# A change to a kernel

A Trainium2 kernel in raw Bass. Each change is traced through the code before it is run; then its result is given, and at the end why.

## The inputs

From the reference program:

~~~python
D_MODEL = 1024
BATCH = 1
SEQ = 1024
DEPTH = 2
CHUNK = 64
Q_BLOCK = 128
EPS = 1e-6
A_HEADS = D_MODEL // 128
A_HEAD_DIM = 64
A_V_DIM = 2 * A_HEAD_DIM
B_HEAD_DIM = 64
B_Q_HEADS = D_MODEL // B_HEAD_DIM
B_KV_HEADS = 4
B_GROUP = B_Q_HEADS // B_KV_HEADS
WINDOW = 128
WINDOW_CHUNKS = WINDOW // CHUNK
D_FF = 4 * D_MODEL
N_A = (DEPTH + 1) // 2
N_B = DEPTH - N_A
kernel_name = "yoco_diffattn_swa_sink_alibi_trunk"
_drawn_inputs = setup_inputs
def setup_inputs(seed: int = 0) -> dict:
    key = jax.random.key(seed)
    ks = jax.random.split(key, 24)
    f32 = jnp.float32
    res_scale = (2.0 * DEPTH) ** -0.5
    def nrm(k, shape, scale):
        return jax.random.normal(k, shape, f32) * scale
    def gain(k, shape):
        return 1.0 + 0.05 * jax.random.normal(k, shape, f32)
    a_qkv_out = 2 * A_HEADS * 2 * A_HEAD_DIM + A_HEADS * A_V_DIM
    return {
        "x": jax.random.normal(ks[0], (BATCH, SEQ, D_MODEL), f32),
        "attn_norm_g": gain(ks[1], (DEPTH, D_MODEL)),
        "mlp_norm_g": gain(ks[2], (DEPTH, D_MODEL)),
        "a_w_qkv": nrm(ks[3], (N_A, D_MODEL, a_qkv_out), D_MODEL ** -0.5),
        "a_q_norm_g": gain(ks[4], (N_A, A_HEAD_DIM)),
        "a_k_norm_g": gain(ks[5], (N_A, A_HEAD_DIM)),
        "a_lambda_q1": nrm(ks[6], (N_A, A_HEAD_DIM), 0.1),
        "a_lambda_k1": nrm(ks[7], (N_A, A_HEAD_DIM), 0.1),
        "a_lambda_q2": nrm(ks[8], (N_A, A_HEAD_DIM), 0.1),
        "a_lambda_k2": nrm(ks[9], (N_A, A_HEAD_DIM), 0.1),
        "a_subln_g": gain(ks[10], (N_A, A_V_DIM)),
        "a_w_o": nrm(ks[11], (N_A, A_HEADS * A_V_DIM, D_MODEL), (A_HEADS * A_V_DIM) ** -0.5 * res_scale),
        "kv_norm_g": gain(ks[12], (D_MODEL,)),
        "w_kv": nrm(ks[13], (D_MODEL, 2 * B_KV_HEADS * B_HEAD_DIM), D_MODEL ** -0.5),
        "kv_k_norm_g": gain(ks[14], (B_HEAD_DIM,)),
        "b_w_q": nrm(ks[15], (N_B, D_MODEL, B_Q_HEADS * B_HEAD_DIM), D_MODEL ** -0.5),
        "b_q_norm_g": gain(ks[16], (N_B, B_HEAD_DIM)),
        "b_sinks": nrm(ks[17], (N_B, B_Q_HEADS), 1.0),
        "b_w_o": nrm(ks[18], (N_B, B_Q_HEADS * B_HEAD_DIM, D_MODEL), (B_Q_HEADS * B_HEAD_DIM) ** -0.5 * res_scale),
        "mlp_w_up": nrm(ks[19], (DEPTH, D_MODEL, D_FF), D_MODEL ** -0.5),
        "mlp_w_down": nrm(ks[20], (DEPTH, D_FF, D_MODEL), D_FF ** -0.5 * res_scale),
    }
def setup_inputs(seed=0):
    import zlib
    import numpy as np
    out = dict(_drawn_inputs(seed))
    spreads = {}
    factors = {'a_q_norm_g': 3.183,
     'a_k_norm_g': 2.784,
     'a_lambda_q1': 5.37,
     'a_lambda_k2': 8.0,
     'kv_norm_g': 7.11,
     'kv_k_norm_g': 8.0,
     'b_q_norm_g': 8.0,
     'b_sinks': 8.0}
    for name, (base, spread) in spreads.items():
        noise = np.random.default_rng([zlib.crc32(name.encode()), seed]).standard_normal(out[name].shape)
        drawn = base * np.exp(spread * noise) if base else spread * noise
        out[name] = __import__('jax').numpy.asarray(drawn.astype(out[name].dtype))
    for name, factor in factors.items():
        out[name] = (out[name] * factor).astype(out[name].dtype)
    return out
~~~

## The kernel

This version passes the check below. Parts that the changes do not touch are left out, as marked.

~~~python
from contextlib import ExitStack
import concourse.bass as bass
import numpy as np
from concourse import mybir
ALU = mybir.AluOpType
ACT = mybir.ActivationFunctionType
F32 = mybir.dt.float32
F32R = mybir.dt.float32r
I32 = mybir.dt.int32
AX_X = mybir.AxisListType.X
P = 128
D = 1024
S = 1024
KC = D // P
NB = S // P
HALF = S // 2
NH = D // P
HD = 64
KVH = 4
GRP = D // HD // KVH
CH = 64
# ... lines 22 to 54 left out
                n += 1
    return uses, n
def plan_b(first0, first1, steps, has_lag):
# ... lines 58 to 66 stand in the diff
            for b in range(2):
                uses["k", b] = n[b]
                n[b] += 1
    return uses, n
# ... lines 71 to 85 left out
def refill_at(k):
    steps = (1, 2, 4, 5, 6, 7, 8, 8, 9, 10, 11, 11, 12, 13)
    return [(s, h) for s in range(SLICES) for h in range(14) if 7 * (NU + 4 * s - 1) + steps[h] == k]
def trunk(nc, io):
    ctx = ExitStack()
    with ctx:
        def sb(name, shape, dt=F32, scope=ctx):
            return scope.enter_context(nc.sbuf_tensor(name, shape, dt))
        def sem(name):
            return ctx.enter_context(nc.semaphore(name))
        ident = sb("ident", [P, P])
# ... lines 97 to 110 left out
        row_r = sb("row_r", [P, NB])
# ... lines 112 to 124 left out
        scope = ExitStack()
# ... lines 126 to 134 left out
        scope = ExitStack()
        x_tok = sb("x_tok", [P, NB, D], F32, scope)
        x_stage = [sb(f"x_stage{i}", [P, HALF], F32, scope) for i in range(4)]
        x_junk = sb("x_junk", [P, D], F32, scope)
# ... lines 139 to 145 stand in the diff
        scope = ExitStack()
        xop23 = sb("xop23", [P, 7, 2, 2, HALF], F32R, scope)
        st = [sb(f"st{i}", [P, 2, HALF], F32, scope) for i in range(2)]
        scope.close()
        scope = ExitStack()
        b_lo = sb("b_lo", [P, KC, S], F32R, scope)
        kraw = sb("kraw", [P, NB, 256], F32, scope)
        kn = sb("kn", [P, NB, 2, HD], F32, scope)
# ... lines 154 to 157 left out
        wTb_hi = sb("wTb_hi", [P, 2, HALF], F32R, scope)
        wTb_lo = sb("wTb_lo", [P, 2, HALF], F32R, scope)
# ... lines 160 to 162 left out
        scope = ExitStack()
# ... lines 164 to 177 left out
        nm_a = [sb(f"nm_a{i}", [P, 2], F32, scope) for i in range(2)]
        rcp_a = sb("rcp_a", [P, 1], F32, scope)
        coef_a = sb("coef_a", [P, 1], F32, scope)
# ... lines 181 to 194 stand in the diff
        rstd_k = sb("rstd_k", [P, NB, KVH], F32, scope)
        rstd_q = [sb(f"rstd_q{i}", [P, GRP], F32, scope) for i in range(4)]
        mx_b = sb("mx_b", [P, GRP], F32, scope)
        nm_b = [sb(f"nm_b{i}", [P, GRP], F32, scope) for i in range(2)]
        esin_b = [sb(f"esin_b{i}", [P, GRP], F32, scope) for i in range(2)]
        es_b = [sb(f"es_b{i}", [P, GRP], F32, scope) for i in range(2)]
# ... lines 201 to 207 stand in the diff
        skip_a = sb("skip_a", [P, 8 * S], F32, scope)
        p1s = [p1, sb("p1_last", [P, S], F32, scope)]
        scope.close()
        w_quad = [sb(f"w_quad{i}", [P, 2, 4, 256], F32) for i in range(2)]
        w_op = sb("w_op", [P, 7, 2, HALF], F32R)
# ... lines 213 to 217 left out
        oT = xT
        head_out = [oT[:, KC - 1, :].rearrange("p (b n) -> p b n", n=P), oraw[:, :, :]]
        score = [ctx.enter_context(nc.psum_tensor(f"score{i}", [P, 2 * HALF], F32)) for i in range(2)]
        proj = ctx.enter_context(nc.psum_tensor("proj", [P, HALF], F32))
        trb = [ctx.enter_context(nc.psum_tensor(f"trb{i}", [P, HALF], F32)) for i in range(2)]
        pv = ctx.enter_context(nc.psum_tensor("pv", [P, HALF], F32))
        bank = [[score[i][:, HALF * h:HALF * (h + 1)] for h in range(2)] for i in range(2)]
# ... lines 225 to 256 left out
        raw_in = [sem(f"raw_in{i}") for i in range(14)]
        xT_in = [sem(f"xT_in{i}") for i in range(KC)]
        y_added, x_kept, b_hi_done, b_split = sem("y_added"), sem("x_kept"), sem("b_hi_done"), sem("b_split")
# ... lines 260 to 272 stand in the diff
        block = ctx.enter_context(nc.Block())
        def chunk_of(t, c, half):
            cols = slice(HALF * half, HALF * (half + 1))
            if isinstance(c, int):
                return t[:, c, cols]
            return t[:, bass.ds(c, 1), cols].rearrange("p a n -> p (a n)")
        def one(t, c):
            return t[:, c:c + 1] if isinstance(c, int) else t[:, bass.ds(c, 1)]
# ... lines 281 to 292 left out
        def uses_a(h, attn, tail, qkv):
# ... lines 294 to 299 left out
            plan, _ = plan_a(k, attn, tail, qkv)
# ... lines 301 to 326 left out
        FINAL = ((0, 0, "P2"), (1, 1, "P5"), (1, 0, "P4"), (0, 1, "P3"))
        def rsqrt_guess(dve, out, vec, n):
            v, sh = vec[:, 0:n], chain_s[:, 0:n]
            dve.drain()
            dve.tensor_scalar(sh, v.bitcast(I32), 1, None, ALU.logical_shift_right)
            dve.drain()
            return dve.tensor_scalar(out.bitcast(I32), sh, -1.0, float(0x5F3759DF), ALU.mult, ALU.add)
        def rsqrt_steps(eng, out, vec, t, n):
            v, t, half_v = vec[:, 0:n], t[:, 0, 0:n], t[:, 1, 0:n]
            for i in range(3):
                if i:
                    eng.drain()
# ... lines 339 to 341 left out
                eng.drain()
                eng.tensor_tensor(t, t, half_v, ALU.mult)
                eng.drain()
                eng.tensor_scalar(t, t, 1.5, None, ALU.add)
                eng.drain()
                last = eng.tensor_tensor(out, out, t, ALU.mult)
            return last
        def pair_of(s, par):
            if s == 1:
                return par, slice(6 * P, 8 * P)
            return 1 - par, slice((s - 3) * P, (s - 1) * P)
        def proj_bank(n):
# ... lines 354 to 359 stand in the diff
        def uses_b(g, lag, proj_on, which):
# ... lines 361 to 367 stand in the diff
        @block.sync
        def _(sp):
            def col(dst, src, done):
                sp.dma_start(dst, src, allow_slow_non_contiguous=True).then_inc(done, 16)
# ... lines 372 to 386 left out
            def load_wa(hq, i):
                for t in range(3):
                    sp.dma_start(wa_raw[i][:, :, t, :],
                                 wqkv[:, 2 * i:2 * i + 2, t, bass.ds(hq * P, P)]).then_inc(wa_in[i], 16)
# ... lines 391 to 405 left out
            def segment(seg):
# ... lines 407 to 470 left out
                def store_out(m):
                    p, t = divmod(m, 4)
                    i, half, _ = FINAL[t]
# ... lines 474 to 547 left out
        def _(pool):
            pool.memset(ident[:, :], 0.0).then_inc(made, 1)
# ... lines 550 to 558 left out
            def neg_distance(dist, junk, n, base, masks):
                for t, sign in ((dist, 1), (junk, -1)):
                    pool.iota(t, [[-sign, n]], base=sign * base, channel_multiplier=sign,
                              allow_small_or_imprecise_dtypes=True)
                    pool.drain()
                    pool.affine_select(out=t, in_=t, compare_op=ALU.is_ge, fill=0.0, base=-sign * base,
                                       pattern=[[sign, n]], channel_multiplier=-sign)
                pool.drain()
                pool.tensor_tensor(dist, dist, junk, ALU.add)
                for rows, cols in masks:
                    pool.drain()
                    last = pool.memset(dist[rows, cols], MASK)
                return last
            neg_distance(dist_a[:, :], p0[1][:, :], S, S - P, [(slice(0, CH), slice(S - CH, S))]).then_inc(made3, 1)
            def split_early(seg):
                hi, lo = a_hi, a_lo
                for c in range(EARLY[seg]):
                    if seg == 0:
                        uses = uses_a(c + 1, True, True, True)
                        for i in range(2):
                            b, before, _ = uses["o", i]
                            pool.wait_ge(tr_free[b], before + 1)
                    else:
                        pool.wait_ge(ot_free, NB * (c // 2 + 1))
                    pool.tensor_copy(hi[:, c, :], oT[:, c, :])
                    pool.drain()
                    pool.tensor_tensor(lo[:, c, :], oT[:, c, :], hi[:, c, :].bitcast(F32), ALU.subtract)\
                        .then_inc(o_split, 1)
            def norm_steps(out, vec, n):
                rsqrt_steps(pool, out, vec, chain_p, n)
                pool.drain()
# ... lines 590 to 610 left out
            pool.tensor_tensor(o, o,
                               rstd_o[:, :].unsqueeze(2).to_broadcast([P, NB, P]), ALU.mult).then_inc(o_normed, 1)
            def segment(seg):
# ... lines 614 to 616 left out
                def add_square(square, half, before):
                    pool.wait_ge(ss_added, before)
                    sh = ss[:, HALF * half:HALF * (half + 1)]
                    pool.tensor_tensor(sh, sh, square, ALU.add).then_inc(ss_added, 1)
# ... lines 621 to 624 left out
                else:
                    pool.wait_ge(ot_free, 32)
# ... lines 627 to 686 left out
            neg_distance(dist_b[:, :], pb[0][:, 0, :], 256, P,
                         [(slice(0, CH), slice(256 - CH, 256)), (slice(CH, P), slice(0, P))])
            pool.drain()
            for i in range(2):
                pool.memset(pb[i][:, :, :], 0.0).then_inc(pz, 1)
            def q_norm(t, par):
                pool.wait_ge(rstdb, t + 2)
                pool.wait_ge(pb_free, t + 2 * NB + 1)
                norm_steps(rstd_q[par][:, :], chain_b[par], GRP)
# ... lines 696 to 702 stand in the diff
                    pool.wait_ge(rstdb, 1)
                    pool.wait_ge(pb_free, NB)
                    norm_steps(rstd_k[:, :, :].rearrange("p a b -> p (a b)"), chain_k, NB * KVH)
                for d in range(2):
                    pool.tensor_tensor(kn[:, :, d, :], kraw[:, :, bass.ds(g * HD, HD)],
                                       rstd_k[:, :, bass.ds(g, 1)].to_broadcast([P, NB, HD]), ALU.mult)\
                        .then_inc(kn_ready, 1)
                for s in range(NB):
                    if s == 1:
                        if lag:
                            pool.wait_ge(sb_max, g * NB)
                        for j in range(GRP):
                            pool.tensor_tensor(bias_b[:, j, :], dist_b[:, :],
# ... lines 716 to 724 stand in the diff
        @block.scalar
        def _(act):
            def copy(out, in_, scale=1.0):
                return nc.scalar.activation(out, in_, ACT.Copy, scale=scale)
            act.wait_ge(gain_in, 16)
            for n in range(2 * KC):
# ... lines 731 to 733 left out
                copy(a_hi[:, c, HALF * half:HALF * (half + 1)], ps, gains[:, 0, c:c + 1]).then_inc(x_hi_done, 1)
                if n >= 4:
                    act.wait_ge(x_stored[n % 4], 16 * (n // 4))
                copy(x_stage[n % 4][:, :], ps).then_inc(x_staged, 1)
            def split_panel(panel, use, slot):
# ... lines 739 to 741 left out
                copy(w_hi[slot], w_raw[slot]).then_inc(w_hi_done, 1)
# ... lines 743 to 757 left out
            def high_wT(uses, s):
                for i in range(2):
                    if ("lag", s, i) in uses:
                        b, _, n = uses["lag", s, i]
# ... lines 762 to 766 left out
            def high_pair(uses, h, s, par):
                b, _, n = uses["pair", s]
# ... lines 769 to 771 left out
                copy(kT_hi[kp][:, cols], trb[b][:, 256:512], one(k_gain, h if s == 1 else h + 1)).then_inc(pair_hi, 1)
# ... lines 773 to 789 left out
            def head(h, par, attn, tail, qkv, more):
                uses = uses_a(h, attn, tail, qkv)
                for s in range(NB):
# ... lines 793 to 805 left out
                    if qkv:
# ... lines 807 to 809 left out
                        rows = qkv_bank(h, s)
                        copy(v_parts[1 - par][:, s, 0, :], rows[:, 256:384], row_r[:, s:s + 1])
                        copy(qk2[:, s % 4, :], rows[:, 0:256]).then_inc(qkv_copied, 1)
                        if at_end and more:
                            wa_split(h + 2, 1, 4)
                        if squares and not at_end or s == 0 and tail:
                            act.drain()
# ... lines 817 to 829 left out
            def evac_o(uses, h):
                for i in range(2):
                    b, _, n = uses["o", i]
                    act.wait_ge(tr_ready, n + 1)
                    copy(chunk_of(oT, h, i), trb[b][:, :], gsub[:, 0:1]).then_inc(tr_free[b], 1)
# ... lines 835 to 848 left out
            for i in range(2):
                b, _, n = last_uses["lag", 0, i]
                act.wait_ge(tr_ready, n + 1)
                copy(wT_hi[:, 4 * i:4 * i + 4, :].rearrange("p a n -> p (a n)"), trb[b][:, :]).then_inc(wT_hi_done, 1)
            square_outputs(NH * 4, 1, NB - 2)
            evac_o(last_uses, NH - 1)
            def wb_split(job, gain):
# ... lines 856 to 858 left out
                for k in range(KC):
                    copy(wb_hi[:, k, :], wb_raw[:, k, :], gains[:, gain, k:k + 1]).then_inc(wb_hi_done, 1)
            def segment(seg):
# ... lines 862 to 865 left out
                def op_of_weights(k):
# ... lines 867 to 877 left out
                    copy(w_part(kind, 0).rearrange("p (k n) -> p k n", n=P), w_full(n, kind)).then_inc(wop_hi, 1)
                def unit_hi(u, slot):
# ... lines 880 to 889 left out
                    copy(x_part(slot, u, 0), quad[u % 2][:, slot, :]).then_inc(op_hi, 1)
# ... lines 891 to 901 left out
                for c in range(EARLY[seg], KC):
# ... lines 903 to 905 left out
                    else:
                        act.wait_ge(ot_free, 32)
                    copy(a_hi[:, c, :], oT[:, c, :]).then_inc(o_split_hi, 1)
# ... lines 909 to 931 left out
                def up_read(n, m):
# ... lines 933 to 941 left out
                    (relu(out, x_bank(n)) if m == 3 else copy(out, x_bank(n))).then_inc(u_copied, 1)
# ... lines 943 to 953 left out
                def refill_hi(s, h):
                    act.wait_ge(raw_in[h], 16 * (SLICES * seg + s + 1))
                    copy(refill_place(h, 0), refill_place(h, 1).bitcast(F32)).then_inc(op_hi, 1)
# ... lines 957 to 963 left out
                def last_hi(n, t):
# ... lines 965 to 968 left out
                    copy(b_hi[:, 2 * (n % 4) + i, cols], xT[:, 2 * (n % 4) + i, cols]).then_inc(b_hi_done, 1)
                def store_out(m):
# ... lines 971 to 973 left out
                    copy(ss[:, HALF * (m % 2):HALF * (m % 2 + 1)], (proj, pv)[m % 2][:, :]).then_inc(out_staged, 1)
# ... lines 975 to 1013 left out
            def raw_and_squares(n, dst, red):
# ... lines 1015 to 1017 left out
                rows = proj_bank(n)[:, 0:256]
                nc.scalar.activation(sq_b[:, :], rows, ACT.Square).then_inc(sqb_done, 1)
                copy(dst, rows).then_inc(pb_free, 1)
            act.wait_ge(ss_sum, 2)
            for s in range(NB):
                raw_and_squares(s, kraw[:, s, :], s)
            wb_split(1, 3)
# ... lines 1025 to 1032 stand in the diff
                uses = uses_b(g, lag, proj_on, which)
                for s in which:
                    t = g * NB + s
                    if (s >= 1 or lag) and (proj_on or s == 0):
                        act.wait_ge(qt_ready, t)
                        copy(qTb_hi[(s - 1) % 2][:, :, :].rearrange("p a n -> p (a n)"), score[1][:, 0:256])\
                            .then_inc(qt_hi, 1)
                    for b in range(2):
                        if ("p", s, b) in uses:
                            act.wait_ge(bm_ready[b], uses["p", s, b] + 1)
                            copy(wTb_hi[:, b, :], trb[b][:, :]).then_inc(bm_hi[b], 1)
# ... lines 1044 to 1047 left out
                    if (s >= 1 or lag) and (proj_on or s == 0):
                        par, lo = (s - 1) % 2, (P if s == 1 else CH)
                        act.wait_ge(nmb_ready, t)
                        for j in range(GRP):
                            nc.scalar.activation(pb[par][:, j, lo:256], pb[par][:, j, lo:256], ACT.Exp,
# ... lines 1053 to 1063 stand in the diff
                            copy(kTb_hi[:, HALF * b:HALF * (b + 1)], trb[b][:, :], heads64[:, 5:6])\
                                .then_inc(bm_hi[b], 1)
            act.wait_ge(x_kept, 16 * 4)
            act.wait_ge(b_split, 16)
            act.wait_ge(pz, 2)
            wb_split(2, 4)
            project_rows(0, 0)
            steps(0, False, True, range(NB))
# ... lines 1072 to 1078 left out
        def _(dve):
            def low(out, full, hi, scale=None):
                if scale is None:
                    return nc.vector.tensor_tensor(out, full, hi.bitcast(F32), ALU.subtract)
                return nc.vector.scalar_tensor_tensor(out=out, in0=full, scalar=scale, in1=hi.bitcast(F32),
                                                      op0=ALU.mult, op1=ALU.subtract)
            dve.wait_ge(gain_in, 16)
            for n in range(2 * KC):
# ... lines 1087 to 1092 left out
                if c % 2 == 0:
                    b = n // 2
                    dve.wait_ge(x_half_in[half], 64)
                    if n:
                        dve.drain()
# ... lines 1098 to 1100 left out
            def row_factors():
                dve.drain()
                nc.vector.tensor_scalar(chain_v[:, 0:NB], msq[:, :], 1.0 / D, EPS, ALU.mult, ALU.add)
                rsqrt_guess(dve, row_r[:, :], chain_v, NB)
                dve.drain()
# ... lines 1106 to 1123 left out
            dve.drain()
            nc.vector.tensor_scalar(k_gain[:, :], k_gain[:, :], heads64[:, 4:5], None, ALU.mult)
            nc.vector.tensor_scalar(gsub[:, :], gsub[:, :], 1.0 - LAM0, None, ALU.mult).then_inc(sinks_done, 1)
            row_factors()
            dve.drain()
# ... lines 1129 to 1131 left out
            dve.drain()
            nc.vector.tensor_scalar(neg_lam[:, :], neg_lam[:, :], -LAM0, None, ALU.add)
            dve.drain().then_inc(row_stats, 1)
            def split_panel(panel, use, slot):
                dve.wait_ge(w_hi_done, panel + 1)
                low(w_lo[slot], w_raw[slot], w_hi[slot]).then_inc(w_lo_done, 1)
# ... lines 1138 to 1195 left out
            def mix(h, s, par, i):
# ... lines 1197 to 1199 left out
                dve.drain()
# ... lines 1201 to 1203 left out
                dve.drain()
                p = p0[s % 2][:, 0:keys]
                nc.vector.scalar_tensor_tensor(out=p, in0=p1s[i][:, 0:keys], scalar=coef_a[:, 0:1], in1=p,
                                               op0=ALU.mult, op1=ALU.add).then_inc(mixed, 1)
            def low_pair(uses, h, s, par):
                b, _, n = uses["pair", s]
# ... lines 1210 to 1213 left out
                low(qT_lo[:, cols], trb[b][:, 0:256], qT_hi[:, cols]).then_inc(tr_free[b], 1)
# ... lines 1215 to 1231 left out
            def low_wT(use, i, block_s, wt):
                b, _, n = use
# ... lines 1234 to 1267 left out
            def segment(seg):
                def add(out, a, b):
# ... lines 1270 to 1277 left out
                def unit_lo(u, slot):
                    dve.wait_ge(op_hi, unit_splits(seg, u, slot))
                    low(x_part(slot, u, 1), quad[u % 2][:, slot, :], x_part(slot, u, 0)).then_inc(op_split, 1)
                def add_x(i):
                    u = i // 2
                    for half in range(2):
# ... lines 1284 to 1288 left out
                        add(xs[:, half, :], bank[i % 2][half], quad[u % 2][:, TILE[i % 2, half], :]).then_inc(xs_ready, 1)
                dve.wait_ge(o_split, seg * KC + EARLY[seg])
                for c in range(EARLY[seg], KC):
                    dve.wait_ge(o_split_hi, seg * (KC - EARLY[0]) + c - EARLY[seg] + 1)
                    low(a_lo[:, c, :], oT[:, c, :], a_hi[:, c, :]).then_inc(o_split, 1)
# ... lines 1294 to 1310 left out
                def factors():
                    dve.wait_ge(ss_sum, 2 * seg + 1)
                    nc.vector.tensor_scalar(msq[:, :], proj[:, 0:NB], 1.0 / D, EPS, ALU.mult, ALU.add)
                    dve.drain()
                    nc.vector.reciprocal(row_r2[:, :], msq[:, :])
                    dve.drain()
# ... lines 1317 to 1319 left out
                def up_add(n, m):
# ... lines 1321 to 1324 left out
                    add(tile, ps, tile).then_inc(u_added, 1)
# ... lines 1326 to 1334 left out
                def up_sums(n, part):
                    q = quad[n % 2]
                    dve.drain()
                    if part == 0:
                        minus(q[:, T1, :], q[:, 4, :], q[:, 0, :]).then_inc(u_summed, 1)
                        minus(q[:, 4, :], q[:, 6, :], q[:, 4, :]).then_inc(u_summed, 1)
                        dve.drain()
# ... lines 1342 to 1344 left out
                def refill_lo(s, h):
                    dve.wait_ge(op_hi, refill_splits(seg, s, h))
                    low(refill_place(h, 1), refill_place(h, 1).bitcast(F32), refill_place(h, 0)).then_inc(op_split, 1)
                def down_add(n, which):
# ... lines 1349 to 1357 left out
                    if which in ("P2", "P5", "P3"):
                        dve.wait_ge(y_added, y_count(seg, n, {"P2": "P1", "P5": "P7", "P3": "P6"}[which]))
                    add(x_c, ps, x_c).then_inc(y_added, 1)
                def last_lo(n, t):
                    i, half, _ = FINAL[t]
# ... lines 1363 to 1365 left out
                    low(b_lo[:, c, cols], xT[:, c, cols], b_hi[:, c, cols]).then_inc(b_split, 1)
# ... lines 1367 to 1401 left out
            nc.vector.tensor_copy(msq[:, :], proj[:, 0:NB]).then_inc(sums_read, 1)
            def norms(t, s):
# ... lines 1404 to 1406 left out
                nc.vector.tensor_reduce(stat_m[:, 0:4], sq_b[:, :].rearrange("p (a d) -> p a d", d=HD), AX_X,
                                        ALU.add).then_inc(redb_done, 1)
                if not isinstance(t, int) or t >= 4:
                    dve.wait_ge(qb_normed, t - 3)
# ... lines 1411 to 1413 left out
                rsqrt_guess(dve, out, vec, 4).then_inc(rstdb, 1)
            for s in range(NB):
                dve.wait_ge(sqb_done, s + 1)
                nc.vector.tensor_reduce(stat_k[:, 4 * s:4 * s + 4], sq_b[:, :].rearrange("p (a d) -> p a d", d=HD),
                                        AX_X, ALU.add).then_inc(redb_done, 1)
                if s == 3:
                    row_factors()
                    dve.drain().then_inc(row_stats, 1)
            wb_split(1, 3)
            dve.wait_ge(redb_done, NB)
            for s in range(NB):
# ... lines 1425 to 1434 stand in the diff
                    t = g * NB + s
                    prev = (s >= 1 or lag) and (proj_on or s == 0)
                    if prev:
                        par = (s - 1) % 2
                        dve.wait_ge(qt_hi, t)
                        low(qTb_lo[par][:, :, :].rearrange("p a n -> p (a n)"), score[1][:, 0:256],
                            qTb_hi[par][:, :, :].rearrange("p a n -> p (a n)")).then_inc(qt_free, 1)
                    for b in range(2):
# ... lines 1443 to 1448 stand in the diff
                        dve.wait_ge(sb_ready, t)
                        if s == 1:
                            dve.wait_ge(biasb_ready, g * GRP + GRP)
                        dve.sem_inc(dve_passed, 1)
                        for j in range(GRP):
                            nc.vector.tensor_tensor_reduce(
                                out=pb[par][:, j, lo:256], in0=score_cols(j, lo),
                                in1=bias_b[:, j, lo:256], scale=1.0, scalar=LOWEST, op0=ALU.add, op1=ALU.max,
                                accum_out=mx_b[:, j:j + 1])
                        dve.drain().then_inc(sb_max, 1)
                        sk = sinks[:, bass.ds(g_p * GRP, GRP)]
                        nc.vector.tensor_tensor(mx_b[:, :], mx_b[:, :], sk, ALU.max)
                        dve.drain()
                        nc.vector.tensor_tensor(esin_b[par][:, :], sk, mx_b[:, :], ALU.subtract)
                        nc.vector.tensor_scalar(nm_b[par][:, :], mx_b[:, :], -1.0, None, ALU.mult)\
                            .then_inc(nmb_ready, 1)
                    if proj_on and (s < NB - 1 or more):
# ... lines 1466 to 1486 stand in the diff
                            low(kTb_lo[:, HALF * b:HALF * (b + 1)], trb[b][:, :], kTb_hi[:, HALF * b:HALF * (b + 1)],
                                heads64[:, 5:6]).then_inc(bm_free[b], 1)
            dve.wait_ge(pz, 2)
            wb_split(2, 4)
            norms(0, 0)
            steps(0, False, True, range(NB))
            with dve.Fori(1, KVH - 1) as g:
# ... lines 1494 to 1499 left out
        def _(pe):
            def mm(out, a, b, start, stop, **kw):
                return nc.tensor.matmul(out, a, b, start=start, stop=stop, **kw)
# ... lines 1503 to 1517 left out
            def small_products():
                pe.wait_ge(sinks_done, 1)
                mm(proj[:, 0:2], ones[0:HD, :], lam_pr[:, :], True, True)
                mm(proj[:, 16:32], ones[0:16, :], sink_dg[:, :], True, True).then_inc(small_mm, 1)
# ... lines 1522 to 1533 left out
            def values(uses, s, block_s, done, vp):
                for i in range(lag_banks(block_s)):
                    b, before, _ = uses["lag", s, i]
# ... lines 1537 to 1545 left out
            def transpose_outputs(uses, done, par):
                pe.wait_ge(o_normed, done)
                for i in range(2):
                    b, before, _ = uses["o", i]
# ... lines 1550 to 1553 left out
            def scores(h, s, par):
# ... lines 1555 to 1560 left out
                for k0 in range(0, P * (s + 1), HALF):
                    k1 = min(k0 + HALF, P * (s + 1))
                    for i, (qT, kT) in enumerate(((qT_hi, kT_hi), (qT_hi, kT_lo), (qT_lo, kT_hi))):
                        for c in range(2):
                            rows = slice(HD * c, HD * (c + 1))
# ... lines 1566 to 1568 left out
            def transpose_pair(uses, h, s):
                b, before, _ = uses["pair", s]
# ... lines 1571 to 1590 left out
            def head(h, par, attn, tail, qkv, more):
                uses = uses_a(h, attn, tail, qkv)
                for s in range(NB):
# ... lines 1594 to 1596 left out
                    lag = ("lag", s, 0) in uses
# ... lines 1598 to 1728 left out
            def project(job, s, between=None):
                n = job * NB + s
                if not isinstance(job, int) or n >= 2 * NB:
                    pe.wait_ge(pb_free, n)
                elif n >= 2:
                    pe.wait_ge(pb_free, n - 1)
# ... lines 1735 to 1752 left out
            pe.wait_ge(sums_read, 1)
# ... lines 1754 to 1756 left out
            def steps(g, lag, proj_on, which, more=True):
                uses = uses_b(g, lag, proj_on, which)
                for s in which:
                    t = g * NB + s
                    prev = (s >= 1 or lag) and (proj_on or s == 0)
                    def transpose_q():
                        pe.wait_ge(qb_normed, t)
                        if not isinstance(g, int) or t >= 2:
                            pe.wait_ge(qt_free, t - 1)
                        for a in range(2):
                            last = nc.tensor.transpose(score[1][:, P * a:P * (a + 1)],
                                                       qraw_b[(s - 1) % 4][:, P * a:P * (a + 1)], ident[:, :])
                        last.then_inc(qt_ready, 1)
# ... lines 1770 to 1777 stand in the diff
                                before = uses["p", s, b]
                                if not isinstance(before, int) or before > 0:
# ... lines 1780 to 1786 stand in the diff
                    else:
                        transpose_both()
                    if prev:
                        par, blk = (s - 1) % 2, (s - 1) % NB
                        pe.wait_ge(qt_free, t)
                        if not isinstance(g, int) or t >= 2:
# ... lines 1793 to 1796 left out
                        lo = P if blk == 0 else CH
                        keys = slice(P * (blk - 1) + lo, P * (blk + 1))
                        for j in range(GRP):
                            rows = slice(HD * (j % 2), HD * (j % 2 + 1))
                            last = three(score_cols(j, lo),
# ... lines 1802 to 1832 stand in the diff
                            before = uses["k", b]
                            if not isinstance(before, int) or before > 0:
                                pe.wait_ge(bm_free[b], before)
                            for i in range(4):
                                last = nc.tensor.transpose(
                                    trb[b][:, P * i:P * (i + 1)],
                                    kn[:, 4 * b + i, :, :].rearrange("p a d -> p (a d)"), ident[:, :])
# ... lines 1840 to 1846 stand in the diff
            segment(1)
_INS = ["x", "attn_norm_g", "mlp_norm_g", "a_w_qkv", "a_q_norm_g", "a_k_norm_g", "a_lambda_q1", "a_lambda_k1",
# ... lines 1849 to 1865 left out
~~~

## The check

Each version is built for the chip and then run in the instruction-level simulator with its race detector on. The run must end, and the outputs must be finite and agree with the reference within bounds. A version can fail by a data race, a semaphore race, a deadlock, NaN or inf, wrong values, a read of memory that it has not written, or a refusal by the build. The simulator fills memory that was never written with NaN and refuses most reads of bytes that still belong to an earlier tile. The race detector takes semaphore waits and drains, with what follows from them, as order. Queue order serves between TensorE's matmuls and transposes, except in the row-tile case below; on another engine it does not order a compute instruction's write after an earlier compute instruction's read, whatever the distance. It also counts as data races, when nothing orders them, two engines on one PSUM bank and 32-partition quadrant, reads included; two matmuls from different row tiles of one tiling mode into one bank and quadrant; and two Pool instructions in which different Q7 cores both read or both write the same 16 partitions, the cores being counted from each operand's start partition. A wait on an engine's compute instruction covers its earlier compute instructions. Most reads of SBUF or PSUM bytes last written under another tensor's name are refused, padding included.

## Change 1, to the kernel above

~~~diff
--- before.py
+++ after.py
@@ -58,9 +58,9 @@
     uses = {}
     n = [first0, first1]
     for s in steps:
-        if (s >= 2 or has_lag) and (len(steps) == NB or s < 2):
+        if s >= 3 or has_lag:
             for b in range(2):
-                if b == 1 or s != 2:
+                if b == 1 or s != 3:
                     uses["p", s, b] = n[b]
                     n[b] += 1
         if s == 0 and len(steps) == NB:
@@ -139,7 +139,8 @@
         scope.close()
         scope = ExitStack()
         b_hi = sb("b_hi", [P, KC, S], F32R, scope)
-        vb = sb("vb", [P, NB, KVH, 2, HD], F32R, scope)
+        v_raw = sb("v_raw", [P, NB, 256], F32, scope)
+        v_two = sb("v_two", [P, NB, 2, P], F32R, scope)
         pb = [sb(f"pb{i}", [P, GRP, 256], F32, scope) for i in range(2)]
         scope.close()
         xop01 = sb("xop01", [P, 7, 2, 2, HALF], F32R)
@@ -181,14 +182,13 @@
         scope.close()
         scope = ExitStack()
         qraw_b = [sb(f"qraw_b{i}", [P, 256], F32, scope) for i in range(4)]
-        osb = [sb(f"osb{i}", [P, GRP, HD], F32, scope) for i in range(2)]
+        pad_o = sb("pad_o", [P, 2 * 256], F32, scope)
         sq_b = sb("sq_b", [P, 256], F32, scope)
         dist_b = sb("dist_b", [P, 256], F32, scope)
         wb_raw = sb("wb_raw", [P, KC, 256], F32, scope)
         wo_b = sb("wo_b", [P, 3, 2, HALF], F32R, scope)
         wb_hi = sb("wb_hi", [P, KC, 256], F32R, scope)
         wb_lo = sb("wb_lo", [P, KC, 256], F32R, scope)
-        osum = sb("osum", [P, GRP, HD], F32, scope)
         stat_k = sb("stat_k", [P, NB * KVH], F32, scope)
         chain_k = sb("chain_k", [P, NB * KVH], F32, scope)
         chain_b = [sb(f"chain_b{i}", [P, GRP], F32, scope) for i in range(4)]
@@ -201,7 +201,7 @@
         sm_b = [sb(f"sm_b{i}", [P, GRP], F32, scope) for i in range(2)]
         den_b = sb("den_b", [P, GRP], F32, scope)
         rc_b = sb("rc_b", [P, GRP], F32, scope)
-        pad_b = sb("pad_b", [P, 176], F32, scope)
+        pad_b = sb("pad_b", [P, 176 + 256], F32, scope)
         bias_b = sb("bias_b", [P, GRP, 256], F32, scope)
         scope.close()
         scope = ExitStack()
@@ -260,13 +260,13 @@
         ss_sum, r2_diag, r2_made = sem("ss_sum"), sem("r2_diag"), sem("r2_made")
         wb_in, wb_hi_done, wb_lo_done = sem("wb_in"), sem("wb_hi_done"), sem("wb_lo_done")
         pb_ready, pb_free, sqb_done, redb_done = sem("pb_ready"), sem("pb_free"), sem("sqb_done"), sem("redb_done")
-        vb_hi_done, rstdb, qb_normed, kn_ready = sem("vb_hi_done"), sem("rstdb"), sem("qb_normed"), sem("kn_ready")
+        v_made, rstdb, qb_normed, kn_ready = sem("v_made"), sem("rstdb"), sem("qb_normed"), sem("kn_ready")
         bm_ready, bm_free = [sem(f"bm_ready{i}") for i in range(2)], [sem(f"bm_free{i}") for i in range(2)]
         bm_hi = [sem(f"bm_hi{i}") for i in range(2)]
         qt_ready, qt_hi, qt_free = sem("qt_ready"), sem("qt_hi"), sem("qt_free")
         sb_ready, sb_max, nmb_ready, expb_done = sem("sb_ready"), sem("sb_max"), sem("nmb_ready"), sem("expb_done")
-        pvb_ready, pvb_free, ot_ready, ot_free = sem("pvb_ready"), sem("pvb_free"), sem("ot_ready"), sem("ot_free")
-        biasb_ready, pz, osb_ready, sums_read = sem("biasb_ready"), sem("pz"), sem("osb_ready"), sem("sums_read")
+        pvb_ready, ot_free, pb_scaled = sem("pvb_ready"), sem("ot_free"), sem("pb_scaled")
+        biasb_ready, pz, sums_read = sem("biasb_ready"), sem("pz"), sem("sums_read")
         out_tr, out_staged = sem("out_tr"), sem("out_staged")
         dve_passed, act_passed = sem("dve_passed"), sem("act_passed")
         out_done = [sem(f"out_done{i}") for i in range(2)]
@@ -354,6 +354,8 @@
             return pv if isinstance(n, int) and n < 2 * NB and n % 2 == 0 else proj
         def qkv_bank(h, s):
             return pv if isinstance(h, int) and h < 0 and s % 2 == 0 else proj
+        def pv_bank(blk):
+            return (pv, bank[1][1])[blk % 2]
         def score_cols(j, lo):
             first = HALF * (j % 2) + 256 * (j // 2)
             return score[0][:, first + lo:first + 256]
@@ -361,7 +363,7 @@
             if isinstance(g, int) and g == 0:
                 plan, _ = plan_b(0, 0, list(which), False)
                 return plan
-            plan, _ = plan_b(-2, -2, list(which), True)
+            plan, _ = plan_b(-3, -3, list(which), True)
             return {k: (g * (8 if k[-1] == 0 else 9)) + n for k, n in plan.items()}
         last_uses = {("lag", 0, i): ((140 + i) % 2, (140 + i) // 2, 140 + i) for i in range(2)}
         last_uses.update({("o", i): ((142 + i) % 2, (142 + i) // 2, 142 + i) for i in range(2)})
@@ -696,7 +698,13 @@
                 v = qraw_b[par][:, :].rearrange("p (a d) -> p a d", d=HD)
                 pool.tensor_tensor(v, v, rstd_q[par][:, :].unsqueeze(2).to_broadcast([P, GRP, HD]), ALU.mult)\
                     .then_inc(qb_normed, 1)
-            def group(g, lag):
+            def two_values(b, g):
+                raw = v_raw[:, b, bass.ds(g * HD, HD)].unsqueeze(1).to_broadcast([P, 2, HD])
+                hi, lo = (v_two[:, b, i, :].rearrange("p (a d) -> p a d", d=HD) for i in range(2))
+                pool.tensor_copy(hi, raw)
+                pool.drain()
+                pool.tensor_tensor(lo, raw, hi.bitcast(F32), ALU.subtract).then_inc(v_made, 1)
+            def group(g, lag, last=False):
                 if lag:
                     pool.wait_ge(sb_max, g * NB - (NB - 1))
                 else:
@@ -716,9 +724,20 @@
                                                one(slopes, g * GRP + (NH + j)).to_broadcast([P, 256]), ALU.mult)\
                                 .then_inc(biasb_ready, 1)
                     q_norm(g * NB + s, s % 4)
+                    if not lag:
+                        for b in range(3 * s, min(3 * s + 3, NB)):
+                            pool.wait_ge(pb_free, NB + b + 1)
+                            two_values(b, 0)
+                    if s < 5 and lag:
+                        pool.wait_ge(pvb_ready, g * NB + (s - (3 if s < 4 else 4)))
+                        two_values(s + 3, g)
+                    elif s >= 5 and not last:
+                        pool.wait_ge(pvb_ready, g * NB + (s - 3))
+                        two_values(s - 5, g + 1)
             group(0, False)
-            with pool.Fori(1, KVH) as g:
+            with pool.Fori(1, KVH - 1) as g:
                 group(g, True)
+            group(KVH - 1, True, True)
             pool.wait_ge(pb_ready, 6 * NB)
             split_early(1)
             segment(1)
@@ -1025,8 +1044,7 @@
             act.wait_ge(row_stats, 2)
             for s in range(NB):
                 act.wait_ge(pb_ready, NB + s + 1)
-                copy(vb[:, s, :, 0, :], proj_bank(NB + s)[:, 0:256].rearrange("p (a d) -> p a d", d=HD),
-                     row_r[:, s:s + 1]).then_inc(vb_hi_done, 1)
+                copy(v_raw[:, s, :], proj_bank(NB + s)[:, 0:256], row_r[:, s:s + 1]).then_inc(pb_free, 1)
             def project_rows(t, s):
                 raw_and_squares(t + 2 * NB, qraw_b[s % 4][:, :], t + NB)
             def steps(g, lag, proj_on, which, more=True):
@@ -1053,11 +1071,14 @@
                                                  bias=nm_b[par][:, j:j + 1], accum_out=sm_b[par][:, j:j + 1])
                         nc.scalar.activation(es_b[par][:, :], esin_b[par][:, :], ACT.Exp).then_inc(expb_done, 1)
                     if s >= 3 or lag:
-                        act.wait_ge(ot_ready, t - 2)
+                        act.wait_ge(pvb_ready, t - 2)
                         o_t = (s - 3) % NB
                         g_o = g if s >= 3 else g - 1
-                        dst = oT[:, bass.ds(g_o * 2, 2), P * o_t:P * (o_t + 1)]
-                        copy(dst, score[1][:, HALF:HALF + 256].rearrange("p (a n) -> p a n", a=2)).then_inc(ot_free, 1)
+                        for e in range(2):
+                            rows = slice(HD * e, HD * (e + 1))
+                            last = copy(oT[rows, bass.ds(g_o * 2, 2), P * o_t:P * (o_t + 1)],
+                                        pv_bank(o_t)[rows, :].rearrange("p (a e n) -> p e a n", e=2, n=P)[:, e, :, :])
+                        last.then_inc(ot_free, 1)
                     if ("k", 0) in uses and s == 0:
                         for b in range(2):
                             act.wait_ge(bm_ready[b], uses["k", b] + 1)
@@ -1425,10 +1446,6 @@
                 nc.vector.tensor_scalar(chain_k[:, 4 * s:4 * s + 4], stat_k[:, 4 * s:4 * s + 4], 1.0 / HD,
                                         msq[:, s:s + 1], ALU.mult, ALU.add)
             rsqrt_guess(dve, rstd_k[:, :, :].rearrange("p a b -> p (a b)"), chain_k, NB * KVH).then_inc(rstdb, 1)
-            for s in range(NB):
-                dve.wait_ge(vb_hi_done, s + 1)
-                low(vb[:, s, :, 1, :], proj_bank(NB + s)[:, 0:256].rearrange("p (a d) -> p a d", d=HD),
-                    vb[:, s, :, 0, :], row_r[:, s:s + 1]).then_inc(pb_free, 1)
             def steps(g, lag, proj_on, which, more=True):
                 uses = uses_b(g, lag, proj_on, which)
                 for s in which:
@@ -1443,6 +1460,16 @@
                         if ("p", s, b) in uses:
                             dve.wait_ge(bm_hi[b], uses["p", s, b] + 1)
                             low(wTb_lo[:, b, :], trb[b][:, :], wTb_hi[:, b, :]).then_inc(bm_free[b], 1)
+                    if (s >= 2 or lag) and (proj_on or s < 2):
+                        lo = P if s == 2 else CH
+                        dve.wait_ge(expb_done, t - 1)
+                        nc.vector.tensor_tensor(den_b[:, :], sm_b[s % 2][:, :], es_b[s % 2][:, :], ALU.add)
+                        dve.drain()
+                        nc.vector.reciprocal(rc_b[:, :], den_b[:, :])
+                        dve.drain()
+                        e = pb[s % 2][:, :, lo:256]
+                        nc.vector.tensor_tensor(e, e, rc_b[:, :].unsqueeze(2).to_broadcast([P, GRP, 256 - lo]), ALU.mult)\
+                            .then_inc(pb_scaled, 1)
                     if prev:
                         lo = P if s == 1 else CH
                         g_p = g if s else g - 1
@@ -1466,21 +1493,6 @@
                         norms(t + 1, s + 1)
                         if s == NB - 2 and more:
                             wb_split(g + 3, 4)
-                    if (s >= 2 or lag) and (proj_on or s < 2):
-                        par = s % 2
-                        dve.wait_ge(expb_done, t - 1)
-                        nc.vector.tensor_tensor(den_b[:, :], sm_b[par][:, :], es_b[par][:, :], ALU.add)
-                        dve.drain()
-                        nc.vector.reciprocal(rc_b[:, :], den_b[:, :])
-                        dve.drain()
-                        dve.wait_ge(pvb_ready, t - 1)
-                        o = pv[:, :].rearrange("p (a b d) -> p a d b", b=2, d=HD)
-                        nc.vector.tensor_reduce(osum[:, :, :], o, AX_X, ALU.add)\
-                            .then_inc(pvb_free, 1)
-                        dve.drain()
-                        nc.vector.tensor_tensor(osb[par][:, :, :], osum[:, :, :],
-                                                rc_b[:, :].unsqueeze(2).to_broadcast([P, GRP, HD]), ALU.mult)\
-                            .then_inc(osb_ready, 1)
                     if ("k", 0) in uses and s == 0:
                         for b in range(2):
                             dve.wait_ge(bm_hi[b], uses["k", b] + 1)
@@ -1770,8 +1782,8 @@
                     def transpose_both():
                         if prev:
                             transpose_q()
-                        if (s >= 2 or lag) and (proj_on or s < 2):
-                            pe.wait_ge(expb_done, t - 1)
+                        if s >= 3 or lag:
+                            pe.wait_ge(pb_scaled, t - 2)
                             for b in range(2):
                                 if ("p", s, b) not in uses:
                                     continue
@@ -1780,7 +1792,7 @@
                                     pe.wait_ge(bm_free[b], before)
                                 for j in range(GRP):
                                     last = nc.tensor.transpose(trb[b][:, P * j:P * (j + 1)],
-                                                               pb[s % 2][:, j, P * b:P * (b + 1)], ident[:, :])
+                                                               pb[(s - 3) % 2][:, j, P * b:P * (b + 1)], ident[:, :])
                                 last.then_inc(bm_ready[b], 1)
                     if proj_on and (s < NB - 1 or more):
                         project(g + 2 + (s + 1) // NB, (s + 1) % NB, transpose_both)
@@ -1802,31 +1814,19 @@
                                          (qTb_hi[par][rows, j // 2, :], qTb_lo[par][rows, j // 2, :]),
                                          (kTb_hi[rows, keys], kTb_lo[rows, keys]), True, True)
                         last.then_inc(sb_ready, 1)
-                    if (s >= 2 or lag) and (proj_on or s < 2):
-                        blk = (s - 2) % NB
-                        g_v = g if s >= 2 else g - 1
-                        if not isinstance(g, int) or t > 2:
-                            pe.wait_ge(pvb_free, t - 2)
+                    if s >= 3 or lag:
+                        blk = (s - 3) % NB
+                        pe.wait_ge(v_made, t - 2)
+                        if t > 4:
+                            pe.wait_ge(ot_free, t - 4)
                         for b in range(2):
                             if ("p", s, b) in uses:
                                 pe.wait_ge(bm_free[b], uses["p", s, b] + 1)
                         kcs = [1] if blk == 0 else [0, 1]
-                        for j in range(GRP):
-                            for kc in kcs:
-                                v = vb[:, blk - 1 + kc, bass.ds(g_v, 1), :, :].rearrange("p a b d -> p (a b d)")
-                                for part in (wTb_hi, wTb_lo):
-                                    last = mm(pv[:, P * j:P * (j + 1)], part[:, kc, P * j:P * (j + 1)], v,
-                                              kc == kcs[0] and part is wTb_hi, kc == 1 and part is wTb_lo)
+                        terms = [(kc, v, w) for kc in kcs for v, w in ((0, wTb_hi), (0, wTb_lo), (1, wTb_hi))]
+                        for n, (kc, v, w) in enumerate(terms):
+                            last = mm(pv_bank(blk)[:, :], v_two[:, blk - 1 + kc, v, :], w[:, kc, :], n == 0, n == len(terms) - 1)
                         last.then_inc(pvb_ready, 1)
-                    if s >= 3 or lag:
-                        pe.wait_ge(osb_ready, t - 2)
-                        if not isinstance(g, int) or t > 3:
-                            pe.wait_ge(ot_free, t - 3)
-                        for a in range(2):
-                            last = nc.tensor.transpose(
-                                score[1][:, HALF + P * a:HALF + P * (a + 1)],
-                                osb[(s - 3) % 2][:, 2 * a:2 * a + 2, :].rearrange("p a d -> p (a d)"), ident[:, :])
-                        last.then_inc(ot_ready, 1)
                     if ("k", 0) in uses and s == 0:
                         pe.wait_ge(kn_ready, g * 2 + 2)
                         for b in range(2):
@@ -1840,7 +1840,7 @@
                             last.then_inc(bm_ready[b], 1)
             project(2, 0)
             steps(0, False, True, range(NB))
-            with pe.Fori(1, KVH - 1) as g:
+            for g in range(1, KVH - 1):
                 steps(g, True, True, range(NB))
             steps(KVH - 1, True, True, range(NB), more=False)
             steps(KVH, True, False, range(3))
~~~

### Trace

1. Hunks in order.
 - `plan_b` moves the "p" uses from s>=2 to s>=3, and the missing bank-0 use from s=2 to s=3.
 - `vb` becomes `v_raw` plus `v_two`.
 - `osb` becomes `pad_o`. `osum` goes and `pad_b` grows by 256 words.
 - Semaphores: `v_made` and `pb_scaled` are new; `vb_hi_done`, `pvb_free`, `ot_ready`, `osb_ready` go.
 - `pv_bank` alternates `pv` and `bank[1][1]`. The `uses_b` offset becomes -3.
 - Pool gains `two_values` and a peeled last group.
 - ACT copies V to `v_raw` and evacuates `pv_bank` straight into `oT`.
 - DVE drops the V low loop and the osum block, and scales `pb` by `rc_b`.
 - PE transposes block t-3, multiplies with `v_two` stationary, drops the output transposes, and unrolls its loop.

2. Space. `vb` had 8·4·2·64·4 = 16384 B. `v_raw` is 8192 and `v_two` is 8·2·128·4 = 8192, so `pb` keeps its place. `osb` was 2·1024 and `pad_o` is 2048. `osum` 1024 moves into `pad_b`, so `bias_b` stays put while `stat_k` through `rc_b` slide down 1024 B. The first write there is the DVE reduction after `sqb_done`, which follows ACT's `pb_ready` wait and so PE's earlier work. The tensors sharing those bytes are in left-out lines, but nothing printed reads them then.

3. Plan counts. Group 0: bank 0 has k=0, then p at s=4..7, total 5. Bank 1 has k, then p at s=3..7, total 6. Formula at g=1: 8-3=5 and 9-3=6. A lag group has bank 0 at s=0,1,2,4..7 plus k = 8, and bank 1 has 9. At g=4 the starts are 29 and 33, with p at s=0,1,2. The counts agree.
 PE's tail is `range(3)`. The tails of ACT and DVE are left out. ACT's must already reach s=2 for its evacuation; DVE now also needs s=2 for `wTb_lo`. That call is not visible.

4. Is the probability buffer right, and free in time? At step t ACT exponentiates block t-1 (`expb_done` = t). DVE at t waits `expb_done, t-1` and scales `pb[s % 2]`, block t-2, making `pb_scaled` = t-1. PE at t waits `pb_scaled, t - 2` (made in DVE step t-1) and transposes `pb[(s - 3) % 2]`, block t-3. First trip t=3: waits 1, made at DVE t=2. Last t=34: waits 32, made at DVE t=33, allowed by `s < 2`.
 DVE then overwrites `pb[(s-1)%2]` with block t-1, the slot PE just read. It first waits `sb_ready, t`, whose matmuls follow those transposes on the in-order PE. The overwrite is ordered. Columns 0:64 stay at the zero memset; block 0 uses lo=P and transposes only b=1.

5. DVE's own reuse, where queue order does not protect a write after a read. `den_b` is followed by drains after its reader. `rc_b` is read by the scale, and the next reciprocal comes after the next step's drain. `mx_b` is read by the `nm_b` op, and the next step's scale section drains before the reductions. `sm_b[s%2]` is rewritten by ACT at t+1 only after `nmb_ready, t+1`, issued behind DVE's read. `esin_b` and `nm_b` of the same parity were read at ACT t-2, covered by `expb_done, t-1`.

6. V values. ACT writes all 256 columns of `v_raw[:, s, :]` and is now the only incrementer of `pb_free`: 1..8 for K, 9..16 for V, then queries. Pool waits `NB + b + 1`. Group 0: s=0 makes blocks 0..2, s=1 3..5, s=2 6..7. `hi` is drained before `lo` reads it, and both are F32R outputs used as matmul operands. All operands start at partition 0, so Q7 ownership agrees.
 PE block t-3 needs count t-2, which is what it waits: t=3 needs 1, t=34 needs 32 = 4·8.

7. Does Pool overwrite a slot still being read? Slot b is read by blocks b and b+1. At s=5 in group g, slot 0 for g+1 waits count 8g+2, so blocks 0 and 1 are finished. At s=7, slot 2 waits 8g+4, blocks through 3. At s=0 of the next group, slot 3 waits 8(g+1)-3 = 8g+5, blocks through 4. At s=3, slot 6 waits 8g+8. At s=4, slot 7 again needs only block 7, and `(s - 4)` gives 8g+8. The last group makes slots 3..7 and stops. Every refill is exact.

8. Could that wait close a cycle? Pool step t waits for pvb count t-3, made in PE step t-1. That step needs `qb_normed` t-1, from Pool step t-2, and `v_made` t-3, made long before. The bias for s=1 is made before that step's pvb wait; Pool's preceding step needs only PE step 8g-1. DVE step 8g gives `sb_max`, then Pool makes the bias, then DVE continues. No cycle. At startup `q_norm(0)` needs `pb_free` 17, while ACT's V copies do not wait for Pool's values.

9. PSUM banks. PE at t writes `pv_bank(t-3)`. The previous user of that bank is block t-5, evacuated at ACT step t-2 with `ot_free` t-4, the waited value. At t=5 it waits 1; t=3 and t=4 are first uses. `pv` was last read by the V copy n=14, and `project(2, 0)` waits `pb_free` 16. `bank[1][1]` was last used in the earlier segment, behind waits on DVE. `qT` stays in `bank[1][0]`, and query projections use `proj`.
 After the loop PE has waited only `ot_free` 30, and the last reads of `pv` and `bank[1][1]` are ACT's. `bank[1][1]` had an ACT reader to the end before too. `add_x` names the score banks for the output projection, whose last operands need `ot_free` 32; PE's segment lines are left out.

10. Mathematics of the new product. Stationary `v_two` [128 keys, 128 = two copies of 64], moving `w[:, kc, :]` [128, 512], output [128, 512] in one bank. Rows 64e+d, columns (j, q) hold head j's transposed output in both halves. ACT reads rows 64e with j = 2a+e into chunk 2g+a, which is where the old transposes of `osb[:, 2a:2a+2]` put it. Terms are hi·hi, hi·lo, lo·hi; the lost lo·lo is tiny. Normalising before the product is linear. For block 0 the list has three terms, with start and stop on first and last.

11. `wTb_hi` is rewritten by ACT after `bm_ready`, whose transposes follow PE's previous product; `wTb_lo` follows through `bm_hi`. DVE's `wb_split(2, 4)` lost the removed loop's waits. Its wait lines are left out, but the low part needs ACT's high part, made after ACT waited `pb_ready` 16.

12. PE's Python loop gives integer g, so `if t > 4` is decidable; `project` handles integer jobs. The other engines' loops index with expressions of g as they did.

13. Weighing. No fault is established. The riskiest new access is Pool's refill of `v_two` under PE's reads, closed by `pool.wait_ge(pvb_ready, g * NB + (s - 3))` and its pair for s<5. Residual doubt lies in DVE's unseen tail call and the handover to segment 1. The forecast is that the version passes.

Verdict before the run: it passes the check (chance of passing: 77 in 100).

### Result

The version passed the check. It also gave the right result on a Trainium2 chip.

## Why change 1 passed

A near version failed with a data race:

~~~text
RaceCondition: Single-core race (core 0)
WRITE(wb_hi) without proper synchronization with prior op READ(w_op) which is PE instruction #6283, but this WRITE is only synchronized with PE instructions through #6280.
Prior Instruction I-20909 :  PE Matmult out=[dt.float32@score0_set+512:[[1024, 128], [1, 512]]] in=[dt.float32r@xop01_set+8192:[[14336, 128], [1, 512]], dt.float32r@w_op_set+2560:[[7168, 128], [1, 128]]] start_tensor_calc=False stop_tensor_calc=False tile_size=(128, 128) tile_position=(0, 0) 
[cut]
~~~

From that version to this one:

~~~diff
--- before.py
+++ after.py
@@ -183,4 +183,5 @@
         scope = ExitStack()
         qraw_b = [sb(f"qraw_b{i}", [P, 256], F32, scope) for i in range(4)]
+        pad_o = sb("pad_o", [P, 2 * 256], F32, scope)
         sq_b = sb("sq_b", [P, 256], F32, scope)
         dist_b = sb("dist_b", [P, 256], F32, scope)
@@ -201,5 +202,5 @@
         den_b = sb("den_b", [P, GRP], F32, scope)
         rc_b = sb("rc_b", [P, GRP], F32, scope)
-        pad_b = sb("pad_b", [P, 176 + 3 * 256], F32, scope)
+        pad_b = sb("pad_b", [P, 176 + 256], F32, scope)
         bias_b = sb("bias_b", [P, GRP, 256], F32, scope)
         scope.close()
~~~

The version holds because its block-t pipeline counts agree (`pb_scaled`, `pvb_ready`, `v_made`, `ot_free`) and because `pad_o` keeps the names from `sq_b` to `wb_lo` at their old bytes. The second was the easiest to break. Removing `osb` frees 2·1024 = 2048 B per partition ahead of `wb_hi`.

Assume that `qraw_b` and `w_quad` start at one base, as the printed scopes suggest. `wb_hi` then starts at 4096 + 2048 + 1024 + 1024 + 8192 + 12288 = 28672 B. `w_op` starts at 16384 B, behind the two `w_quad` tensors, so `wb_hi` begins at `w_op` element 3072. Without `pad_o` it begins at 26624 B, element 2560. That is the offset in the message, `w_op_set+2560`, read by PE instruction #6283, while the `wb_hi` write is ordered only behind PE through #6280.

The near version moved the same 512 words into `pad_b`, which stands behind `wb_hi`. That kept `bias_b` in place but not `wb_hi`. With `pad_o` the write starts past that operand, as it did when `osb` stood there. The lines of the weight split that set the wait are left out, so its exact reach is likely rather than shown.

The deciding rule is the message's: a write over bytes an earlier matmul reads needs an order behind that matmul.

The trace in hindsight. The forecast was right. Steps 4, 6, 7 and 9 decided it: the recounted waits (32 of `pb_scaled` at t=34, 8g+2 for slot 0, `ot_free` t-4 for a bank) all hold. Step 2 gave only sizes for `pad_o` and never asked which later tensor it holds in place, the risk the near run exposes. Step 2's remark on the slid small tensors, step 3's unseen tails, step 9's handover to segment 1 and step 11's weight split rested on left-out lines; the pass settles these for the check.

To carry over. When a tensor is removed from a scope whose bytes other names reuse, compute the new start of every tensor behind it and compare it with the operands the existing waits cover. A pad must stand ahead of the tensor it is to hold in place, since equal totals do not suffice.
